# A change to a kernel

A Trainium2 kernel in Tile. Each change is traced through the code before it is run; then its result is given, and at the end why.

## The inputs

From the reference program:

~~~python
D_MODEL = 1024
BATCH = 1
SEQ = 512
DEPTH = 2
CHUNK = 64
HEAD_DIM = 64
SWA_HEADS = 8
SWA_KV_HEADS = 2
SWA_GROUP = SWA_HEADS // SWA_KV_HEADS
SWA_WINDOW = 128
SWA_WIN_CHUNKS = (SWA_WINDOW + CHUNK - 1) // CHUNK
RWKV_HEADS = 4
RWKV_W_RANK = 64
RWKV_A_RANK = 64
RWKV_G_RANK = 128
RWKV_GN_EPS = 64e-5
FOX_HEADS = 4
FOX_BLOCK = 128
DSA_HEADS = 4
IDX_HEADS = 4
IDX_DIM = 64
DSA_TOPK_MAX = 256
DSA_BLOCK = 128
D_FF = 2816
N_EXPERTS = 8
TOP_K = 2
D_FF_EXPERT = 1408
N_DENSE = (DEPTH + 1) // 2
N_MOE = DEPTH // 2
N_BRANCHES = 4
DN_ALPHA = (2 * DEPTH) ** 0.25
DN_BETA = (8 * DEPTH) ** -0.25
LN_EPS = 1e-5
ATTN_SCALE = HEAD_DIM ** -0.5
IDX_SCALE = IDX_DIM ** -0.5
IDX_W_SCALE = IDX_HEADS ** -0.5
SWA_Q = SWA_HEADS * HEAD_DIM
SWA_KV = SWA_KV_HEADS * HEAD_DIM
RWKV_W = RWKV_HEADS * HEAD_DIM
FOX_W = FOX_HEADS * HEAD_DIM
DSA_W = DSA_HEADS * HEAD_DIM
MIX_WIDTHS = (SWA_Q, RWKV_W, FOX_W, DSA_W)
MIX_WIDTH = SWA_Q + RWKV_W + FOX_W + DSA_W
D_IN = sum(IN_GROUPS)
~~~

The reference program's inputs, by name, type and shape:

~~~text
x: float32 [1, 512, 1024]
w_in: float32 [2, 1024, 7368]
swa_sinks: float32 [2, 8]
rwkv_mu: float32 [2, 1024]
rwkv_w0: float32 [2, 256]
rwkv_w_up: float32 [2, 64, 256]
rwkv_a0: float32 [2, 256]
rwkv_a_up: float32 [2, 64, 256]
rwkv_g_up: float32 [2, 128, 256]
rwkv_k_k: float32 [2, 256]
rwkv_k_a: float32 [2, 256]
rwkv_r_k: float32 [2, 4, 64]
rwkv_gn_g: float32 [2, 256]
rwkv_gn_b: float32 [2, 256]
fox_f_bias: float32 [2, 4]
gate_bias: float32 [2, 4, 1024]
w_branch: float32 [2, 1280, 1024]
w_out: float32 [2, 1024, 1024]
ln_g: float32 [2, 2, 1024]
ln_b: float32 [2, 2, 1024]
ffn_w1: float32 [1, 1024, 2816]
ffn_w3: float32 [1, 1024, 2816]
ffn_w2: float32 [1, 2816, 1024]
router_w: float32 [1, 1024, 8]
router_b: float32 [1, 8]
exp_w1: float32 [1, 8, 1024, 1408]
exp_w3: float32 [1, 8, 1024, 1408]
exp_w2: float32 [1, 8, 1408, 1024]
~~~

## The kernel

This version passes the check below. Parts that the changes do not touch are left out, as marked.

~~~python
import math
from contextlib import ExitStack
import numpy as np
import concourse.bass as bass
import concourse.tile as tile
from concourse import mybir
F32 = mybir.dt.float32
F32R = mybir.dt.float32r
BF16 = mybir.dt.bfloat16
I32 = mybir.dt.int32
AF = mybir.ActivationFunctionType
OP = mybir.AluOpType
AX = mybir.AxisListType
PSUM = bass.MemoryType.PSUM
P = 128
T = 512
D = 1024
KB = D // P
TB = T // P
FF = 2816
FB = FF // P
NE = 8
FE = 1408
EB = FE // P
C = 64
NCH = T // C
ALPHA = math.sqrt(2.0)
NEG = -1.0e30
REPL = -3.4e38
INADM = -3.0e38
SWA0, RWKV0, FOX0, DSA0, GATE0 = 0, 768, 1792, 2564, 3272
TAGS = dict(rw=26, qk=10, o=12, pt=7, v=4, x=8, lc=4)
WBUFS = (2, 3)
MBUFS = dict(wraw=4, whi=3, wlo=3)
NS = 160
NR = 3
HOT = 1000000
PTAGS = dict(mm=3, s=1, t=1, o=1, r=1, y=1)
VC_SWA, VC_FOX, VC_F, VC_DSA, VC_WI = 0, 128, 384, 388, 452
NVC = 456
# ... lines 41 to 47 stand in the diff
        self.pp = ctx.enter_context(tc.tile_pool(name="pp", bufs=2, space=PSUM))
        with tc.tile_pool(name="tmpc", bufs=1) as tp:
            self.consts(tp)
        self.scope = ctx.enter_context(ExitStack())
        self.vec = self.scope.enter_context(tc.tile_pool(name="vec", bufs=1))
        self.sp = self.scope.enter_context(tc.tile_pool(name="sp", bufs=2))
        self.rf = self.scope.enter_context(tc.tile_pool(name="rf", bufs=1))
    def tap(self, name, ap):
        if name in self.taps:
            self.nc.sync.dma_start(self.taps[name], ap)
    def ps(self, tag):
        return self.pp.tile([P, 512], F32, name="ps_" + tag, tag=tag, bufs=PTAGS[tag])
    def bt(self, tag, dt=F32):
        return self.rf.tile([P, T], dt, name="bt_" + tag, tag=tag, bufs=TAGS[tag])
    def raw(self):
        return self.wp.tile([P, 1024], F32, name="wraw", tag="wraw", bufs=WBUFS[0])
    def split(self, src, n, tag="w"):
        nc = self.nc
        hi = self.wp.tile([P, 1024], F32R, name="whi", tag="whi", bufs=WBUFS[1])
        lo = self.wp.tile([P, 1024], F32R, name="wlo", tag="wlo", bufs=WBUFS[1])
        shp = src.shape
        h, l = hi[:, :n], lo[:, :n]
# ... lines 70 to 72 left out
        with self.tc.high_priority():
            nc.scalar.copy(h, src)
            nc.vector.tensor_sub(l, src, h.bitcast(F32))
        return h, l
    def load_w(self, src, k, n):
        raw = self.raw()[:, :k * n].rearrange("p (k c) -> p k c", k=k)
        with self.tc.high_priority():
            self.nc.sync.dma_start(raw, src.rearrange("(k p) c -> p k c", p=P))
        return self.split(raw, k * n)
    def mm3(self, ps, wh, wl, xh, xl, start, stop):
        mm = self.nc.tensor.matmul
        mm(ps, wh, xh, start=start, stop=False)
        mm(ps, wh, xl, start=False, stop=False)
        mm(ps, wl, xh, start=False, stop=stop)
    def consts(self, tp):
# ... lines 88 to 90 left out
        nc.gpsimd.affine_select(self.ident, self.ident, pattern=[[1, P]], base=0, channel_multiplier=-1,
                                compare_op=OP.is_equal, fill=0.0)
# ... lines 93 to 100 left out
        nc.gpsimd.affine_select(self.m_causal, self.m_causal, pattern=[[-1, P]], base=0, channel_multiplier=1,
                                compare_op=OP.is_ge, fill=NEG)
        self.tri = cp.tile([P, P], F32, name="tri")
        nc.vector.memset(self.tri, 1.0)
        nc.gpsimd.affine_select(self.tri, self.tri, pattern=[[1, P]], base=0, channel_multiplier=-1,
                                compare_op=OP.is_ge, fill=0.0)
# ... lines 107 to 112 left out
        for half in range(2):
# ... lines 114 to 123 left out
        for par in range(2):
            for r in range(2):
                s = self.m_rw[64 * r:64 * r + 64, par, :]
                ac = 0 if par == 0 else 1
                for cb in range(2):
                    strict = cb == ac
                    sub = s[:, 64 * cb:64 * cb + 64]
                    nc.gpsimd.affine_select(sub, sub, pattern=[[1, 64]], base=-1 if strict else 0,
                                            channel_multiplier=-1, compare_op=OP.is_ge, fill=0.0)
# ... lines 133 to 144 left out
        nc.gpsimd.iota(ii, pattern=[[0, 1]], base=0, channel_multiplier=1)
        nc.gpsimd.iota(jj, pattern=[[1, 64]], base=0, channel_multiplier=0)
# ... lines 147 to 159 left out
        for l in range(6):
            nc.vector.tensor_scalar(t, jqf[:, 0, l], -1.0, 1.0, op0=OP.mult, op1=OP.add)
            nc.vector.tensor_scalar(t, t, iqf[:, 0, l:l + 1], None, op0=OP.mult)
            nc.vector.scalar_tensor_tensor(self.lev[:, l], jqf[:, 1, l], iqf[:, 1, l:l + 1], t,
                                           op0=OP.is_equal, op1=OP.mult)
        self.lev0t = cp.tile([P, 64], F32, name="lev0t")
        nc.vector.tensor_scalar(t, iqf[:, 0, 0:1].to_broadcast([P, 64]), -1.0, 1.0, op0=OP.mult, op1=OP.add)
        nc.vector.tensor_mul(t, t, jqf[:, 0, 0])
        nc.vector.scalar_tensor_tensor(self.lev0t, jqf[:, 1, 0], iqf[:, 1, 0:1], t, op0=OP.is_equal, op1=OP.mult)
# ... lines 169 to 173 left out
    def load_x(self, src):
        self.x = []
        for tb in range(TB):
            xt = [self.bt(self.xtag), self.bt(self.xtag)]
            for h in range(2):
                self.nc.sync.dma_start(xt[h], src[tb * P:(tb + 1) * P, h * 512:(h + 1) * 512])
            self.x.append(xt)
    def store_x(self, tb, dst):
        for h in range(2):
            self.nc.sync.dma_start(dst[tb * P:(tb + 1) * P, h * 512:(h + 1) * 512], self.x[tb][h])
    def new_xt(self):
        self.xh = self.xp.tile([P, KB, T], F32R, name="xh", tag="xh")
        self.xl = self.xp.tile([P, KB, T], F32R, name="xl", tag="xl")
    def transpose_x(self, tb, tags=("mm", "s")):
        nc = self.nc
        ts = slice(tb * P, (tb + 1) * P)
        for hf in range(2):
            pt = self.ps(tags[hf])
            for j in range(4):
                nc.tensor.transpose(pt[:, j * P:(j + 1) * P], self.x[tb][hf][:, j * P:(j + 1) * P], self.ident)
            p3 = pt.rearrange("p (a b) -> p a b", a=4)
            h = self.xh[:, hf * 4:hf * 4 + 4, ts]
            nc.scalar.copy(h, p3)
            nc.vector.tensor_sub(self.xl[:, hf * 4:hf * 4 + 4, ts], p3, h.bitcast(F32))
    def ln_consts(self, layer, which):
        nc = self.nc
        out = []
        for n in ("ln_g", "ln_b"):
            t = [self.bt(self.ctag), self.bt(self.ctag)]
            for h in range(2):
                nc.sync.dma_start(t[h], self.I[n][layer, which:which + 1, h * 512:(h + 1) * 512].to_broadcast([P, 512]))
            out.append(t)
        return out
    def stats(self, tb, half):
# ... lines 208 to 214 stand in the diff
        nc.vector.bn_aggr(mv, self.st[tb].rearrange("p a b -> p (a b)"))
# ... lines 216 to 221 stand in the diff
            nc.vector.scalar_tensor_tensor(x[h], x[h], rs, b[h], op0=OP.mult, op1=OP.add)
    def load_vecs(self, layer):
        nc, I = self.nc, self.I
        rows = self.bt("pt")[0:64, 0:P]
        self.vo = {}
        r = 0
        nc.vector.memset(rows, 0.0)
        for name, src in (("mu", I["rwkv_mu"][layer]), ("w0", I["rwkv_w0"][layer]), ("a0", I["rwkv_a0"][layer]),
                          ("k_k", I["rwkv_k_k"][layer]), ("k_a", I["rwkv_k_a"][layer]),
                          ("r_k", I["rwkv_r_k"][layer].rearrange("h d -> (h d)")),
                          ("gb", I["gate_bias"][layer].rearrange("i d -> (i d)"))):
            n = src.shape[0] // P
            nc.sync.dma_start(rows[r:r + n, :], src.rearrange("(n p) -> n p", p=P))
            self.vo[name] = r
            r += n
        pt = self.ps("r")
        nc.tensor.transpose(pt[:, 0:64], rows, self.ident[0:64, 0:64])
        self.V = self.vec.tile([P, 64], F32, name="V", tag="V")
        nc.vector.tensor_copy(self.V, pt[:, 0:64])
# ... lines 241 to 243 left out
        nc.vector.tensor_scalar(self.V1[:, m:m + 8], self.V[:, m:m + 8], -1.0, 1.0, op0=OP.mult, op1=OP.add)
        self.nsink = self.vec.tile([P, 8], F32, name="nsink", tag="nsink")
        nc.sync.dma_start(self.nsink, I["swa_sinks"][layer:layer + 1, :].to_broadcast([P, 8]))
        nc.vector.tensor_scalar(self.nsink, self.nsink, -1.0, None, op0=OP.mult)
        self.fb = self.vec.tile([P, 4], F32, name="fb", tag="fb")
        nc.sync.dma_start(self.fb, I["fox_f_bias"][layer:layer + 1, :].to_broadcast([P, 4]))
        self.gn = self.vec.tile([P, 2, 256], F32, name="gn", tag="gn")
        nc.sync.dma_start(self.gn[:, 0], I["rwkv_gn_g"][layer:layer + 1, :].to_broadcast([P, 256]))
        nc.sync.dma_start(self.gn[:, 1], I["rwkv_gn_b"][layer:layer + 1, :].to_broadcast([P, 256]))
        self.wa_up = self.vec.tile([P, 256], F32, name="wa_up", tag="wa_up")
        nc.sync.dma_start(self.wa_up[0:64], I["rwkv_w_up"][layer])
        nc.sync.dma_start(self.wa_up[64:128], I["rwkv_a_up"][layer])
        self.g_up = self.vec.tile([P, 256], F32, name="g_up", tag="g_up")
        nc.sync.dma_start(self.g_up, I["rwkv_g_up"][layer])
    def vcol(self, name, g, half=False):
        t = self.V1 if half else self.V
        return t[:, self.vo[name] + g:self.vo[name] + g + 1]
    def load_cols(self, layer, pieces):
        raw = self.raw().rearrange("p (k c) -> p k c", k=KB)
        o = 0
        with self.tc.high_priority():
            for c0, n in pieces:
                self.nc.sync.dma_start(raw[:, :, o:o + n],
                                       self.I["w_in"][layer, :, c0:c0 + n].rearrange("(k p) c -> p k c", p=P))
# ... lines 268 to 271 left out
        ps = self.ps("mm")
# ... lines 273 to 310 left out
    def v_proj(self, layer):
        nc, I = self.nc, self.I
        accs = [self.ps(t) for t in ("s", "t", "o", "mm")]
        w = I["w_in"][layer]
        for q in range(4):
            raw = self.raw()[:, :2 * NVC].rearrange("p (k c) -> p k c", k=2)
# ... lines 317 to 322 left out
            for kk in range(2):
                k = q * 2 + kk
                for tb in range(TB):
                    ts = slice(tb * P, (tb + 1) * P)
# ... lines 327 to 332 left out
        for tb in range(TB):
# ... lines 334 to 337 left out
    def attend(self, s3, nh, nk, nsink=None):
# ... lines 339 to 341 left out
        nm = mx[:, 2:2 + nh]
# ... lines 343 to 360 left out
        pt = self.ps("t")
# ... lines 362 to 370 left out
    def quad(self, b, nk, logits, kblocks, vcol, o, nsink=None):
# ... lines 372 to 391 left out
        ts = slice(b * P, (b + 1) * P)
        for g in range(2):
            self.put_o(o[g], ts, ot[:, g * P:(g + 1) * P])
    def new_o(self, key, tag="o"):
        self.o[key] = self.bt(tag, F32R), self.bt(tag, F32R)
        return self.o[key]
    def put_o(self, o, ts, ps):
        hi, lo = o
# ... lines 400 to 421 left out
        for tb in range(TB):
# ... lines 423 to 429 left out
        for off in (0, 32):
            nc.vector.tensor_sub(lf[:, :, off:off + 4], z[:, 0], z[:, 1])
        cps = self.ps("s")
        for tb in range(TB):
# ... lines 434 to 440 left out
        nc.scalar.activation(cx, cps, AF.Copy, scale=-8.0)
# ... lines 442 to 507 left out
    def rwkv_prep(self, g, r, k, wa, th, bonus):
# ... lines 509 to 517 left out
        for tb in range(TB):
# ... lines 519 to 526 left out
        for tb in range(TB):
# ... lines 528 to 531 left out
        ps = self.ps("r")
        nc.tensor.matmul(ps, self.wa_up[0:64, gs], th[0:64], start=True, stop=True)
        lw = self.bt("rw")
        nc.scalar.activation(lw, ps, AF.Tanh, scale=0.5, bias=self.vcol("w0", g, True))
        nc.vector.tensor_scalar(lw, lw, -0.5 * c, -0.5 * c, op0=OP.mult, op1=OP.add)
        ps = self.ps("r")
        nc.tensor.matmul(ps, self.wa_up[64:128, gs], wa[64:128], start=True, stop=True)
        a = self.bt("rw")
        nc.scalar.activation(a, ps, AF.Tanh, scale=0.5, bias=self.vcol("a0", g, True))
        nc.vector.tensor_scalar(a, a, 0.5, 0.5, op0=OP.mult, op1=OP.add)
        L, e_cur = self.bt("rw"), self.bt("rw")
        for tb in range(TB):
            ts = slice(tb * P, (tb + 1) * P)
# ... lines 545 to 549 left out
        nc.scalar.activation(e_neg, L, AF.Exp, scale=-1.0)
# ... lines 551 to 557 left out
        for q in range(2):
            for par in range(2):
                rows = slice(64 * par, 64 * par + 64)
                s0, s1 = (0, 1) if par == 0 else (1, 0)
                cs = slice(4 * q, 4 * q + 4)
# ... lines 563 to 566 left out
        for tb in range(TB):
# ... lines 568 to 571 left out
    def rwkv(self, layer, pr):
# ... lines 573 to 583 left out
        nc.scalar.activation(gl, gl, AF.Tanh, scale=0.5)
# ... lines 585 to 593 left out
        for tb in range(TB):
            ts = slice(tb * P, (tb + 1) * P)
# ... lines 596 to 600 left out
            for half in range(2):
                src = slice(64 * half, 64 * half + 64)
# ... lines 603 to 613 left out
        for c0 in (0, 4):
# ... lines 615 to 701 left out
            for tb in (c0 // 2, c0 // 2 + 1):
                yps = self.ps("y")
                for half in range(2):
                    ch = 2 * tb + half
                    yr = slice(64 * half, 64 * half + 64)
# ... lines 707 to 717 left out
                    for g in range(2):
                        for par in range(2):
                            rows = slice(64 * par, 64 * par + 64)
                            h = 2 * g + par
                            rs = ARt[g][ch // 4][:, ch % 4, 1 - par]
# ... lines 723 to 744 left out
                ts = slice(tb * P, (tb + 1) * P)
# ... lines 746 to 748 left out
                st = bp.tile([P, 4, 6], F32, name="gst", tag="gst", bufs=2)
                mv = bp.tile([P, 4, 2], F32, name="gmv", tag="gmv", bufs=2)
# ... lines 751 to 753 left out
                rs = bp.tile([P, 4], F32, name="grs", tag="grs", bufs=2)
# ... lines 755 to 776 left out
        ps = self.proj_b(layer, (GATE0 + i * D + c * P, P))
# ... lines 778 to 781 left out
    def merge(self, layer):
        tc, nc, I = self.tc, self.nc, self.I
# ... lines 784 to 792 left out
        for n, (name, i, nkb, r0) in enumerate(order):
            wb = I["w_branch"][layer, r0:r0 + nkb * P, :]
            oh = [self.o[(name, k)][0] for k in range(nkb)]
# ... lines 796 to 803 left out
                ps = self.ps("mm")
# ... lines 805 to 818 left out
        if layer == 1:
            self.scope.close()
            self.xtag, self.ctag = "x", "lc"
            self.sp = self.rf = self.ctx.enter_context(tc.tile_pool(name="mp", bufs=1))
        self.proj_a(lambda k0, nk, c0: I["w_out"][layer, k0 * P:(k0 + nk) * P, c0:c0 + 512], KB,
                    lambda k, ts: (mh[k][:, ts], ml[k][:, ts]), layer, 0)
    def proj_a(self, wsrc, nk, lhs, layer, which):
# ... lines 826 to 829 left out
        def mm(acc, k, tb, h, l):
            ah, al = lhs(k, slice(tb * P, (tb + 1) * P))
            nc.tensor.matmul(acc, ah, h, start=k == 0, stop=False)
            nc.tensor.matmul(acc, ah, l, start=False, stop=False)
            nc.tensor.matmul(acc, al, h, start=False, stop=k == nk - 1)
        def take(tb, half, acc):
            xs = self.x[tb][half]
            nc.vector.scalar_tensor_tensor(xs, xs, ALPHA, acc, op0=OP.mult, op1=OP.add)
            self.stats(tb, half)
        for half in range(2):
# ... lines 840 to 863 left out
        self.xsrc = self.xs[layer * 2 + which]
    def hot(self):
        return self.tc.high_priority(HOT)
# ... lines 867 to 871 left out
    def after(self, layer, which, tb):
        self.store_x(tb, self.xs[layer * 2 + which])
# ... lines 874 to 877 left out
        if f"x{layer}{which}_{tb}" in self.taps:
            for h in range(2):
                self.nc.sync.dma_start(self.taps[f"x{layer}{which}_{tb}"][:, h * 512:h * 512 + 512], self.x[tb][h])
    def hidden(self, w1, w3, nf):
        nc = self.nc
        gh, gl = [], []
        for f in range(nf):
                pss = []
                for w in (w1, w3):
                    h, l = self.load_w(w[:, f * P:(f + 1) * P], KB, P)
                    ps = self.ps("mm")
                    for k in range(KB):
                        self.mm3(ps, h[:, k], l[:, k], self.xh[:, k], self.xl[:, k], k == 0, k == KB - 1)
                    pss.append(ps)
                s = self.bt("pt")
                nc.scalar.activation(s, pss[0], AF.Silu)
                nc.vector.tensor_mul(s, s, pss[1])
                a, b = [self.bt("rw" if i < 26 else "qk" if i < 36 else "o", F32R) for i in (2 * f, 2 * f + 1)]
                nc.scalar.copy(a, s)
                nc.vector.tensor_sub(b, s, a.bitcast(F32))
                gh.append(a)
                gl.append(b)
        return gh, gl
    def ffn(self):
        I = self.I
        gh, gl = self.hidden(I["ffn_w1"][0], I["ffn_w3"][0], FB)
        self.proj_a(lambda k0, nk, c0: I["ffn_w2"][0, k0 * P:(k0 + nk) * P, c0:c0 + 512], FB,
                    lambda k, ts: (gh[k][:, ts], gl[k][:, ts]), 0, 1)
    def moe_raw(self):
        i = self.nraw = getattr(self, "nraw", -1) + 1
        return self.alt("wraw", i, WBUFS[0], F32)
    def alt(self, tag, i, nb, dt):
        n = nb + MBUFS[tag]
# ... lines 911 to 921 stand in the diff
            nc.vector.tensor_sub(lo[:, :n], src, hi[:, :n].bitcast(F32))
        return hi, lo
    def route_begin(self):
        nc, I, mp = self.nc, self.I, self.rf
        self.rw = mp.tile([P, KB, NE], F32, name="rwt")
        nc.sync.dma_start(self.rw, I["router_w"][0].rearrange("(k p) e -> p k e", p=P))
        self.rb = mp.tile([P, NE], F32, name="rb")
        nc.sync.dma_start(self.rb, I["router_b"][0:1, :].to_broadcast([P, NE]))
        it = lambda name, shape, pat, base, cm: (mp.tile([P] + shape, F32, name=name), pat, base, cm)
        self.num = {}
        for name, n, pat, base, cm in (("e", NE, [[1, NE]], 0, 0), ("s", NS, [[1, NS]], 0, 0),
                                       ("t", TB, [[P, TB]], 0, 1)):
            t = mp.tile([P, n], F32, name="num_" + name)
            nc.gpsimd.iota(t, pattern=pat, base=base, channel_multiplier=cm, allow_small_or_imprecise_dtypes=True)
            self.num[name] = t
        new = lambda name, shape: mp.tile([P] + shape, F32, name=name)
        self.tris = mp.tile([P, P], BF16, name="tris")
        nc.vector.memset(self.tris, 1.0)
        nc.gpsimd.affine_select(self.tris, self.tris, pattern=[[1, P]], base=-1, channel_multiplier=-1,
                                compare_op=OP.is_ge, fill=0.0)
        self.ones2 = mp.tile([P, P], BF16, name="ones2")
# ... lines 943 to 949 stand in the diff
                       allow_small_or_imprecise_dtypes=True)
        self.top = new("top", [TB, 8])
        self.idx = mp.tile([P, TB, 8], mybir.dt.uint32, name="idx")
        self.idf = new("idf", [TB, 2])
        self.oh = new("oh", [2, TB, NE])
        self.M = mp.tile([P, TB, NE], BF16, name="M")
        self.cum = new("cum", [TB, NE])
        self.rank = new("rank", [TB, NE])
    def route_tb(self, tb):
        nc, mp = self.nc, self.rf
        xT = mp.tile([P, KB, P], F32, name="xT", tag="xg", bufs=2)
        for hf in range(2):
            pt = self.ps("mm")
            for j in range(4):
                nc.tensor.transpose(pt[:, j * P:(j + 1) * P], self.x[tb][hf][:, j * P:(j + 1) * P], self.ident)
            p3 = pt.rearrange("p (a b) -> p a b", a=4)
            (nc.vector.tensor_copy if hf else nc.scalar.copy)(xT[:, hf * 4:hf * 4 + 4], p3)
        ps = self.ps("r")
        for k in range(KB):
            nc.tensor.matmul(ps[:, 0:NE], xT[:, k], self.rw[:, k], start=k == 0, stop=k == KB - 1)
        lg = mp.tile([P, NE], F32, name="lg", tag="lg", bufs=2)
        nc.vector.tensor_add(lg, ps[:, 0:NE], self.rb)
        nc.vector.max(self.top[:, tb], lg)
        nc.vector.max_index(self.idx[:, tb], self.top[:, tb], lg)
        nc.vector.tensor_copy(self.idf[:, tb], self.idx[:, tb, 0:2])
        for j in range(2):
            nc.vector.tensor_scalar(self.oh[:, j, tb], self.num["e"], self.idf[:, tb, j:j + 1], None, op0=OP.is_equal)
        nc.vector.tensor_add(self.M[:, tb], self.oh[:, 0, tb], self.oh[:, 1, tb])
        ps = self.ps("y")
        for b in range(tb + 1):
            nc.tensor.matmul(ps[:, 0:NE], self.tris if b == tb else self.ones2, self.M[:, b], start=b == 0, stop=b == tb)
        nc.vector.tensor_copy(self.cum[:, tb], ps[:, 0:NE])
        nc.vector.scalar_tensor_tensor(self.rank[:, tb], ps[:, 0:NE], 1.0, self.M[:, tb], op0=OP.add, op1=OP.mult)
    def dispatch(self):
        nc, mp = self.nc, self.rf
# ... lines 985 to 991 stand in the diff
        for e in range(NE):
            oh = mp.tile([P, TB, NS], BF16, name="ohs", tag="ohs", bufs=3)
            for tb in range(TB):
                nc.vector.tensor_scalar(oh[:, tb], self.sb, self.rank[:, tb, e:e + 1], None, op0=OP.is_equal)
            for tb in range(TB):
                nc.tensor.matmul(p2[:, e], oh[:, tb, 0:P], self.pb[:, tb], start=tb == 0, stop=tb == TB - 1,
                                 skip_group_check=True)
            r = 32 * (e % 4)
            for tb in range(TB):
                nc.tensor.matmul(p2[r:r + 32, 8 + e // 4], oh[:, tb, P:NS], self.pb[:, tb], start=tb == 0,
                                 stop=tb == TB - 1, skip_group_check=True)
            if e == 0:
                number(0, 1)
                self.tokens(0)
            if e == 3:
                number(1, 4)
                number(8, 9)
                self.more_tokens(0)
# ... lines 1010 to 1015 stand in the diff
                                          in_offset=bass.IndirectOffsetOnAxis(ap=col, axis=0))
        return t
    def tokens(self, e):
        nc = self.nc
        g = self.gather(self.xsrc, self.tok[:, e:e + 1], "xg")
        self.turn_rows(g, e % 2)
    def turn_rows(self, g, i):
        nc = self.nc
        for hf in range(2):
            pt = self.ps("ry"[hf])
            for j in range(4):
                nc.tensor.transpose(pt[:, j * P:(j + 1) * P], g[:, (hf * 4 + j) * P:(hf * 4 + j + 1) * P], self.ident)
            p3 = pt.rearrange("p (a b) -> p a b", a=4)
            h = self.xe[:, i, 0, hf * 4:hf * 4 + 4]
            nc.scalar.copy(h, p3)
            nc.vector.tensor_sub(self.xe[:, i, 1, hf * 4:hf * 4 + 4], p3, h.bitcast(F32))
    def more_tokens(self, q):
        nc = self.nc
        g = self.gather(self.xsrc, self.tok[:, 8 + q:9 + q], "xo")
        self.xo = self.rf.tile([P, KB, P], F32, name="xo", tag="xo", bufs=1)
        for hf in range(2):
            pt = self.ps("ry"[hf])
            for j in range(4):
                nc.tensor.transpose(pt[:, j * P:(j + 1) * P], g[:, (hf * 4 + j) * P:(hf * 4 + j + 1) * P], self.ident)
            p3 = pt.rearrange("p (a b) -> p a b", a=4)
            (nc.vector.tensor_copy if hf else nc.scalar.copy)(self.xo[:, hf * 4:hf * 4 + 4], p3)
    def triple(self):
        i = self.ntr = getattr(self, "ntr", -1) + 1
        return [self.ps(t) for t in (("mm", "mm", "mm") if i % 2 == 0 else ("s", "t", "o"))]
    def mm3x(self, ps, ah, al, wh, wl, start, stop):
        mm = self.nc.tensor.matmul
# ... lines 1047 to 1068 stand in the diff
                    mm(ps[:, :n], xh[:, k], a, start=k == 0, stop=False)
                    mm(ps[:, :n], xh[:, k], b, start=False, stop=False)
                    mm(ps[:, :n], xl[:, k], a, start=False, stop=k == KB - 1)
                raws.append(r3)
            for i in range(2):
                for j in range(2):
                    q = 32 * (2 * i + j)
                    mm(po[q:q + 32, :n], self.xo[:, k0 + i, r:r + 32], raws[j][:, i], start=k0 == 0,
                       stop=k0 == KB - 2, skip_group_check=True)
        g = self.rf.tile([P, 512], F32, name="g", tag="g", bufs=3)
        with self.tc.high_priority():
            nc.scalar.activation(g[:, :n], pa[:, :n], AF.Silu)
            nc.vector.tensor_mul(g[:, :n], g[:, :n], pb[:, :n])
            go = self.rf.tile([P, 512], F32, name="go", tag="go", bufs=2)
            nc.scalar.copy(go[:, :n], po[:, :n])
        return g, go, c, n
    def turn_main(self, g, c, n, gt):
        nc = self.nc
        nb = n // P
        pt = self.ps("r")
        for j in range(nb):
            nc.tensor.transpose(pt[:, j * P:(j + 1) * P], g[:, j * P:(j + 1) * P], self.ident)
        p3 = pt[:, :n].rearrange("p (a b) -> p a b", a=nb)
        h = gt[:, 0, c * 4:c * 4 + nb]
        with self.tc.high_priority():
            nc.scalar.copy(h, p3)
            nc.vector.tensor_sub(gt[:, 1, c * 4:c * 4 + nb], p3, h.bitcast(F32))
    def turn(self, st):
        nc = self.nc
        g, go, c, n = st
        nb = n // P
        gt, gto = self.gT
        self.turn_main(g, c, n, gt)
        pt = self.ps("y")
        for j in range(nb):
            nc.tensor.matmul(pt[:, j * 64:(j + 1) * 64], go[:, j * P:(j + 1) * P], self.ident64, start=True, stop=True)
        p3 = pt[:, :nb * 64].rearrange("p (a b) -> p a b", a=nb)
        o = gto[:, c * 4:c * 4 + nb]
        with self.tc.high_priority():
            nc.scalar.activation(o, p3[:, :, 0:32], AF.Silu)
            nc.vector.tensor_mul(o, o, p3[:, :, 32:64])
    def new_gT(self):
        self.gT = (self.rf.tile([P, 2, EB, P], F32R, name="gt", tag="gt", bufs=2),
                   self.rf.tile([P, EB, 32], F32, name="gto", tag="gto", bufs=2))
    def down(self, e, gT):
        nc, I = self.nc, self.I
        mm = nc.tensor.matmul
        gt, gto = gT
        p0, p1, po = self.triple()
        for f0 in range(0, EB, 2):
            fs = range(f0, min(EB, f0 + 2))
            raws = []
            for f in fs:
                raw = self.moe_raw()
                with self.tc.high_priority():
                    nc.sync.dma_start(raw, I["exp_w2"][0, e, f * P:(f + 1) * P, :])
                h, l = self.moe_split(raw)
                for hf, ps in enumerate((p0, p1)):
                    a, b = h[:, hf * 512:(hf + 1) * 512], l[:, hf * 512:(hf + 1) * 512]
                    mm(ps, gt[:, 0, f], a, start=f == 0, stop=False)
                    mm(ps, gt[:, 0, f], b, start=False, stop=False)
                    mm(ps, gt[:, 1, f], a, start=False, stop=f == EB - 1)
                raws.append(raw)
            for f, raw in zip(fs, raws):
                for hf in range(2):
# ... lines 1134 to 1139 stand in the diff
            nc.scalar.copy(y[:, 0:512], p0)
            nc.vector.tensor_copy(y[:, 512:], p1)
            nc.gpsimd.dma_start(self.Y[e * P:(e + 1) * P, :], y)
            nc.scalar.copy(yo, po)
        return yo
    def down_more(self, e, yo):
        nc = self.nc
        ps = self.ps("y")
# ... lines 1148 to 1154 stand in the diff
        tc, nc, I, mp = self.tc, self.nc, self.I, self.rf
        mm = nc.tensor.matmul
        new = lambda name, shape, dt=F32: mp.tile([P] + shape, dt, name=name)
        nt = NE * NR
        ps = self.ps("r")
        for b in range(TB):
            mm(ps[:, 0:NE], self.ones2, self.M[:, b], start=b == 0, stop=b == TB - 1)
        cnt = new("cnt", [NE])
        nc.vector.tensor_copy(cnt, ps[:, 0:NE])
        mx = new("cmax", [1])
        nc.vector.tensor_reduce(mx, cnt, op=OP.max, axis=AX.X)
        mxi = new("cmaxi", [1], I32)
        nc.vector.tensor_copy(mxi, mx)
        most = nc.values_load(mxi[0:1, 0:1], min_val=0, max_val=T)
        with tc.If(most > NS):
            num = mp.tile([P, T], F32, name="num_f", tag="g", bufs=3)
            nc.gpsimd.iota(num, pattern=[[1, T]], base=0, channel_multiplier=0, allow_small_or_imprecise_dtypes=True)
            need = new("need", [NE, NR])
            for j in range(NR):
                nc.vector.tensor_scalar(need[:, :, j], cnt, float(-NS - P * j), None, op0=OP.add)
            nc.vector.tensor_scalar(need, need, 0.0, None, op0=OP.max)
            needi = new("needi", [NE, NR], I32)
            nc.vector.tensor_copy(needi, need)
            d_need = dp.tile([1, nt], I32, name="d_need")
            nc.sync.dma_start(d_need, needi[0:1].rearrange("p e j -> p (e j)"))
            tk = self.ps("y")
            for e in range(NE):
                for j in range(NR):
                    oh = mp.tile([P, TB, P], F32, name="ohr", tag="go", bufs=2)
                    nc.vector.scalar_tensor_tensor(oh[:, :, 0:P], num[:, None, 0:P].to_broadcast([P, TB, P]),
                                                   float(1 + NS + P * j),
                                                   self.rank[:, :, e:e + 1].to_broadcast([P, TB, P]), op0=OP.add,
                                                   op1=OP.is_equal)
                    q = e * NR + j
                    for b in range(TB):
                        mm(tk[:, q:q + 1], oh[:, b, 0:P], self.num["t"][:, b:b + 1], start=b == 0, stop=False,
                           skip_group_check=True)
                        mm(tk[:, q:q + 1], oh[:, b, 0:P], self.ones, start=False, stop=b == TB - 1,
                           skip_group_check=True)
            tf = new("tf", [nt])
            nc.vector.tensor_scalar(tf, tk[:, 0:nt], -1.0, None, op0=OP.add)
            t0 = new("t0", [nt])
            nc.vector.tensor_scalar(t0, tf, 0.0, None, op0=OP.max)
            ti = new("ti", [nt], I32)
            nc.vector.tensor_copy(ti, t0)
            d_tf = dp.tile([nt, P], F32, name="d_tf")
# ... lines 1201 to 1219 left out
    def rest_tile(self, e, q, d_tf, d_ti, d_cw, num):
        tc, nc, I, mp = self.tc, self.nc, self.I, self.rf
        mm = nc.tensor.matmul
        new = lambda name, shape, dt=F32: mp.tile([P] + shape, dt, name=name)
        tf, ti, cw = new("q_tf", [1]), new("q_ti", [1], I32), new("q_cw", [TB])
        nc.sync.dma_start(tf, d_tf[bass.ds(q, 1), :].rearrange("o p -> p o"))
        nc.sync.dma_start(ti, d_ti[bass.ds(q, 1), :].rearrange("o p -> p o"))
        nc.sync.dma_start(cw, d_cw[bass.ds(e, 1)].rearrange("o p b -> p (o b)"))
        self.turn_rows(self.gather(self.xsrc, ti, "xg"), 0)
        xh, xl = self.xe[:, 0, 0], self.xe[:, 0, 1]
        gt = mp.tile([P, 2, EB, P], F32R, name="gt", tag="gt", bufs=2)
        for c in range(3):
            n = min(512, FE - c * 512)
            cs = slice(c * 512, c * 512 + n)
            pa, pb, _ = self.triple()
            for w, ps in ((I["exp_w1"], pa), (I["exp_w3"], pb)):
                for k0 in range(0, KB, 2):
                    raw = self.moe_raw()[:, :2 * n]
                    for i in range(2):
                        k = k0 + i
                        nc.sync.dma_start(raw[:, i * n:(i + 1) * n],
                                          w[0, bass.ds(e, 1), k * P:(k + 1) * P, cs].rearrange("o p c -> p (o c)"))
                    h, l = self.moe_split(raw)
                    for i in range(2):
                        k = k0 + i
                        a, b = h[:, i * n:(i + 1) * n], l[:, i * n:(i + 1) * n]
                        self.mm3x(ps[:, :n], xh[:, k], xl[:, k], a, b, k == 0, k == KB - 1)
            g = mp.tile([P, 512], F32, name="g", tag="g", bufs=3)
            nc.scalar.activation(g[:, :n], pa[:, :n], AF.Silu)
            nc.vector.tensor_mul(g[:, :n], g[:, :n], pb[:, :n])
            self.turn_main(g, c, n, gt)
        p0, p1, _ = self.triple()
        for f in range(EB):
            raw = self.moe_raw()
            nc.sync.dma_start(raw, I["exp_w2"][0, bass.ds(e, 1), f * P:(f + 1) * P, :].rearrange("o p c -> p (o c)"))
            h, l = self.moe_split(raw)
            for hf, ps in enumerate((p0, p1)):
                hs = slice(hf * 512, (hf + 1) * 512)
                self.mm3x(ps, gt[:, 0, f], gt[:, 1, f], h[:, hs], l[:, hs], f == 0, f == EB - 1)
        y = mp.tile([P, D], F32, name="yr", tag="yr", bufs=2)
        nc.scalar.copy(y[:, 0:512], p0)
        nc.vector.tensor_copy(y[:, 512:], p1)
        oh = mp.tile([P, T], F32, name="go", tag="go", bufs=2)
        nc.vector.tensor_scalar(oh, num, tf, None, op0=OP.is_equal)
        for b in range(TB):
            for hf in range(2):
                ps = self.ps("ry"[hf])
                mm(ps, oh[:, b * P:(b + 1) * P], y[:, hf * 512:(hf + 1) * 512], start=True, stop=True)
                xs = self.x[b][hf]
                nc.vector.scalar_tensor_tensor(xs, ps, cw[:, b:b + 1], xs, op0=OP.mult, op1=OP.add)
    def slots(self):
# ... lines 1271 to 1290 stand in the diff
        wt = self.wt = new("wt", [TB, 2])
        top = self.top
        nc.vector.tensor_sub(wt[:, :, 1], top[:, :, 1], top[:, :, 0])
        nc.scalar.activation(wt[:, :, 1], wt[:, :, 1], AF.Exp)
        nc.vector.tensor_scalar(wt[:, :, 0], wt[:, :, 1], 1.0, None, op0=OP.add)
        nc.vector.reciprocal(wt[:, :, 0], wt[:, :, 0])
# ... lines 1297 to 1302 stand in the diff
        with self.hot():
            self.dispatch()
# ... lines 1305 to 1313 stand in the diff
            if e + 1 < NE:
                self.tokens(e + 1)
            for c in (1, 2):
                st = self.up(e, c)
                if c == 1:
                    if e > 0:
                        self.down_more(e - 1, yo)
                    self.turn(st)
            last = st
            if e == 3:
# ... lines 1324 to 1354 stand in the diff
        for tb in range(TB):
            n.transpose_x(tb)
        n.mixer(0)
        if stage < 2:
            return
        n.ffn()
        if stage < 3:
            return
        n.mixer(1)
        n.moe(dp)
_INS = ["x", "w_in", "swa_sinks", "rwkv_mu", "rwkv_w0", "rwkv_w_up", "rwkv_a0", "rwkv_a_up", "rwkv_g_up", "rwkv_k_k",
        "rwkv_k_a", "rwkv_r_k", "rwkv_gn_g", "rwkv_gn_b", "fox_f_bias", "gate_bias", "w_branch", "w_out", "ln_g",
        "ln_b", "ffn_w1", "ffn_w3", "ffn_w2", "router_w", "router_b", "exp_w1", "exp_w3", "exp_w2"]
def kernel(**inputs):
    import concourse.bacc as bacc
    from concourse.bass_utils import run_bass_kernel_spmd
    nc = bacc.Bacc("TRN2", target_bir_lowering=False, num_devices=1)
    arrays, args = {}, {}
# ... lines 1373 to 1376 left out
    out = nc.dram_tensor("out_0_dram", (1, T, D), F32, kind="ExternalOutput").ap()
# ... lines 1378 to 1381 left out
~~~

## The check

Each version is built for the chip and then run in the instruction-level simulator with its race detector on. The run must end, and the outputs must be finite and agree with the reference within bounds. A version can fail by a data race, a semaphore race, a deadlock, NaN or inf, wrong values, a read of memory that it has not written, or a refusal by the build. The simulator fills memory that was never written with NaN and refuses most reads of bytes that still belong to an earlier tile. Tile gives a tile its slot at its first write; tiles of one tag take their slots in the order in which the code first writes them, while other ready work may be reordered; a deadlock over slots is found when the kernel is built.

## Change 1, to the kernel above

~~~diff
--- before.py
+++ after.py
@@ -41,7 +41,7 @@
 class Net:
     def __init__(self, tc, I, out, ctx, taps=None):
         self.tc, self.nc, self.I, self.out, self.taps = tc, tc.nc, I, out, taps or {}
-        self.ctx, self.xtag, self.ctag, self.st = ctx, "pt", "v", {}
+        self.ctx, self.xtag, self.ctag, self.st, self.pre = ctx, "pt", "v", {}, {}
         self.const = ctx.enter_context(tc.tile_pool(name="const", bufs=1))
         self.xp = ctx.enter_context(tc.tile_pool(name="xp", bufs=1))
         self.wp = ctx.enter_context(tc.tile_pool(name="wp", bufs=2))
@@ -208,7 +208,7 @@
         if half == 0:
             self.st[tb] = self.sp.tile([P, 2, 6], F32, name="bst", tag="bst", bufs=4)
         self.nc.vector.bn_stats(self.st[tb][:, half], self.x[tb][half])
-    def layer_norm(self, tb, g, b):
+    def layer_norm(self, tb, g, b, spread=False):
         nc = self.nc
         x = self.x[tb]
         mv = self.sp.tile([P, 2], F32, name="mv", tag="mv", bufs=2)
@@ -216,6 +216,14 @@
         rs = self.sp.tile([P, 1], F32, name="rs", tag="rs", bufs=2)
         nc.vector.tensor_scalar(rs, mv[:, 1:2], 1e-5, None, op0=OP.add)
         nc.gpsimd.tensor_tensor(rs, rs, self.mhalf[:, 0:1], op=OP.pow)
+        if spread:
+            nm = self.sp.tile([P, 1], F32, name="nm", tag="nm", bufs=2)
+            nc.vector.scalar_tensor_tensor(nm, mv[:, 0:1], -1.0, rs, op0=OP.mult, op1=OP.mult)
+            for h in range(2):
+                nc.scalar.activation(x[h], x[h], AF.Identity, scale=rs, bias=nm)
+                nc.vector.tensor_mul(x[h], x[h], g[h])
+                nc.gpsimd.tensor_add(x[h], x[h], b[h])
+            return
         for h in range(2):
             nc.vector.scalar_tensor_tensor(x[h], x[h], mv[:, 0:1], g[h], op0=OP.subtract, op1=OP.mult)
         for h in range(2):
@@ -911,11 +919,12 @@
         if i % n < nb:
             return self.wp.tile([P, 1024], dt, name=tag, tag=tag, bufs=nb)
         return self.rf.tile([P, 1024], dt, name="m" + tag, tag="m" + tag, bufs=MBUFS[tag])
-    def moe_split(self, src):
-        nc = self.nc
-        i = self.nsp = getattr(self, "nsp", -1) + 1
-        hi = self.alt("whi", i, WBUFS[1], F32R)
-        lo = self.alt("wlo", i, WBUFS[1], F32R)
+    def moe_split(self, src, hi=None, lo=None):
+        nc = self.nc
+        if hi is None:
+            i = self.nsp = getattr(self, "nsp", -1) + 1
+            hi = self.alt("whi", i, WBUFS[1], F32R)
+            lo = self.alt("wlo", i, WBUFS[1], F32R)
         n = src.shape[-1]
         with self.tc.high_priority():
             nc.scalar.copy(hi[:, :n], src)
@@ -943,7 +952,8 @@
         nc.vector.memset(self.ones2, 1.0)
         self.sb = mp.tile([P, NS], BF16, name="num_sb")
         nc.vector.tensor_scalar(self.sb, self.num["s"], 1.0, None, op0=OP.add)
-        self.pb = mp.tile([P, TB, 2], BF16, name="num_pb")
+        self.pb = mp.tile([P, TB, 3], BF16, name="num_pb")
+        nc.vector.memset(self.pb[:, :, 2], 1.0)
         nc.gpsimd.iota(self.pb[:, :, 0], pattern=[[0, TB]], base=0, channel_multiplier=1,
                        allow_small_or_imprecise_dtypes=True)
         nc.gpsimd.iota(self.pb[:, :, 1], pattern=[[1, TB]], base=0, channel_multiplier=0,
@@ -985,7 +995,8 @@
         ps = self.ps("o")
         self.tok = mp.tile([P, 10], I32, name="tok")
         tf = mp.tile([P, 10], F32, name="tok_f")
-        p2 = ps[:, 0:20].rearrange("p (e j) -> p e j", j=2)
+        self.own = mp.tile([P, 10], F32, name="own")
+        p2 = ps[:, 0:30].rearrange("p (e j) -> p e j", j=3)
         def number(a, b):
             nc.vector.tensor_scalar(tf[:, a:b], p2[:, a:b, 1], float(P), None, op0=OP.mult)
             nc.vector.tensor_add(self.tok[:, a:b], tf[:, a:b], p2[:, a:b, 0])
@@ -1010,6 +1021,8 @@
             if e == 7:
                 number(4, 8)
                 number(9, 10)
+        nc.vector.tensor_scalar(tf, p2[:, :, 2], -1.0, None, op0=OP.add)
+        nc.vector.tensor_add(self.own, tf, self.tok)
     def gather(self, src, col, name):
         t = self.rf.tile([P, D], F32, name=name, tag="xg", bufs=2)
         self.nc.gpsimd.indirect_dma_start(out=t, out_offset=None, in_=src,
@@ -1047,22 +1060,37 @@
         mm(ps, ah, wh, start=start, stop=False)
         mm(ps, ah, wl, start=False, stop=False)
         mm(ps, al, wh, start=False, stop=stop)
+    def load_up(self, e, c, k0, j, raw=None):
+        key = (e, c, k0, j)
+        if key not in self.pre:
+            n = min(512, FE - c * 512)
+            raw = (raw or self.moe_raw())[:, :2 * n]
+            w = self.I[("exp_w1", "exp_w3")[j]][0, e, k0 * P:(k0 + 2) * P, c * 512:c * 512 + n]
+            with self.tc.high_priority():
+                self.nc.sync.dma_start(raw.rearrange("p (k c) -> p k c", k=2), w.rearrange("(k p) c -> p k c", p=P))
+            return raw, None
+        return self.pre.pop(key)
+    def preload(self, n):
+        mp = self.rf
+        for i in range(n):
+            k0, j = i // 2 * 2, i % 2
+            raw, hi, lo = [mp.tile([P, 1024], F32 if t == "wraw" else F32R, name="m" + t, tag="m" + t, bufs=MBUFS[t])
+                           for t in ("wraw", "whi", "wlo")]
+            raw, _ = self.load_up(0, 0, k0, j, raw)
+            self.pre[(0, 0, k0, j)] = raw, self.moe_split(raw, hi, lo)
     def up(self, e, c):
         nc, I = self.nc, self.I
         mm = nc.tensor.matmul
         n = min(512, FE - c * 512)
-        cs = slice(c * 512, c * 512 + n)
         pa, pb, po = self.triple()
         r = 32 * (e % 4)
         xh, xl = self.xe[:, e % 2, 0], self.xe[:, e % 2, 1]
         for k0 in range(0, KB, 2):
             raws = []
-            for j, (w, ps) in enumerate(((I["exp_w1"], pa), (I["exp_w3"], pb))):
-                raw = self.moe_raw()[:, :2 * n]
+            for j, ps in enumerate((pa, pb)):
+                raw, hl = self.load_up(e, c, k0, j)
                 r3 = raw.rearrange("p (k c) -> p k c", k=2)
-                with self.tc.high_priority():
-                    nc.sync.dma_start(r3, w[0, e, k0 * P:(k0 + 2) * P, cs].rearrange("(k p) c -> p k c", p=P))
-                h, l = self.moe_split(raw)
+                h, l = hl or self.moe_split(raw)
                 for i in range(2):
                     k = k0 + i
                     a, b = h[:, i * n:(i + 1) * n], l[:, i * n:(i + 1) * n]
@@ -1134,6 +1162,8 @@
                     q = 32 * (2 * (f % 2) + hf)
                     mm(po[q:q + 32], gto[:, f], raw[:, hf * 512:(hf + 1) * 512], start=f < 2, stop=f >= EB - 2,
                        skip_group_check=True)
+        if e == NE - 1:
+            return p0, p1, po
         y = self.rf.tile([P, D], F32, name="yr", tag="yr", bufs=2)
         yo = self.rf.tile([P, 512], F32, name="yo", tag="yo", bufs=1)
         with self.tc.high_priority():
@@ -1148,7 +1178,7 @@
         nc.tensor.matmul(ps[0:64], self.ident64, yo, start=True, stop=True)
         ys = self.rf.tile([64, 512], F32, name="ys", tag="ys", bufs=2)
         nc.vector.tensor_copy(ys, ps[0:64])
-        r = NE * P + 32 * e
+        r = (NE - 1) * P + 32 * e
         for hf in range(2):
             nc.gpsimd.dma_start(self.Y[r:r + 32, hf * 512:(hf + 1) * 512], ys[32 * hf:32 * hf + 32])
     def rest(self, dp):
@@ -1271,20 +1301,23 @@
         nc, mp = self.nc, self.rf
         new = lambda name, shape: mp.tile([P] + shape, F32, name=name)
         off = new("off", [NE])
-        nc.vector.tensor_scalar(off, self.num["e"], 32.0 - P, float(NE * P - P), op0=OP.mult, op1=OP.add)
+        nc.vector.tensor_scalar(off, self.num["e"], 32.0 - P, float((NE - 2) * P), op0=OP.mult, op1=OP.add)
         s = new("slot", [TB, NE])
         t = new("slot_t", [TB, NE])
+        keep = new("keep", [TB, NE])
         bc = lambda a: a[:, None].to_broadcast([P, TB, NE])
+        nc.vector.tensor_scalar(keep, self.cum, float(NS), None, op0=OP.is_lt)
+        nc.vector.memset(keep[:, :, NE - 1:NE], 0.0)
         nc.vector.scalar_tensor_tensor(s, bc(self.num["e"]), float(P), self.cum, op0=OP.mult, op1=OP.add)
         nc.vector.scalar_tensor_tensor(t, self.cum, float(P), bc(off), op0=OP.is_ge, op1=OP.mult)
         nc.vector.tensor_add(s, s, t)
-        nc.vector.scalar_tensor_tensor(s, self.cum, float(NS), s, op0=OP.is_lt, op1=OP.mult)
+        nc.vector.tensor_mul(s, s, keep)
         sf = new("slot_f", [2, TB])
         kp = new("slot_k", [2, TB])
         for j in range(2):
             nc.vector.tensor_mul(t, self.oh[:, j], s)
             nc.vector.tensor_reduce(sf[:, j], t, op=OP.add, axis=AX.X)
-            nc.vector.scalar_tensor_tensor(t, self.cum, float(NS), self.oh[:, j], op0=OP.is_lt, op1=OP.mult)
+            nc.vector.tensor_mul(t, self.oh[:, j], keep)
             nc.vector.tensor_reduce(kp[:, j], t, op=OP.add, axis=AX.X)
         self.slot = mp.tile([P, 2, TB], I32, name="slot_i")
         nc.vector.tensor_copy(self.slot, sf)
@@ -1297,6 +1330,59 @@
         nc.vector.tensor_mul(wt[:, :, 1], wt[:, :, 1], wt[:, :, 0])
         self.wk = new("wk", [TB, 2])
         nc.vector.tensor_mul(self.wk, wt, kp.rearrange("p j t -> p t j"))
+        self.wl = new("wl", [TB])
+        t2 = new("wl2", [TB])
+        nc.vector.tensor_mul(self.wl, self.oh[:, 0, :, NE - 1], wt[:, :, 0])
+        nc.vector.tensor_mul(t2, self.oh[:, 1, :, NE - 1], wt[:, :, 1])
+        nc.vector.tensor_add(self.wl, self.wl, t2)
+    def take_rows(self):
+        nc = self.nc
+        for tb in range(TB):
+            for j in range(2):
+                t = self.gather(self.Y, self.slot[:, j, tb:tb + 1], "yg")
+                for half in range(2):
+                    xs = self.x[tb][half]
+                    nc.vector.scalar_tensor_tensor(xs, t[:, half * 512:(half + 1) * 512], self.wk[:, tb, j:j + 1], xs,
+                                                   op0=OP.mult, op1=OP.add)
+    def last_begin(self):
+        nc, mp = self.nc, self.rf
+        num = mp.tile([P, T], F32, name="num_t", tag="go", bufs=2)
+        nc.gpsimd.iota(num, pattern=[[1, T]], base=0, channel_multiplier=0, allow_small_or_imprecise_dtypes=True)
+        ido = mp.tile([P, 2], F32, name="ido")
+        nc.vector.memset(ido, -1.0)
+        for h in range(2):
+            for i in range(2):
+                r = 32 * (2 * i + h)
+                nc.vector.tensor_copy(ido[r:r + 32, h:h + 1], self.own[96:128, 9:10])
+        self.ohl = []
+        for n, col in enumerate((self.own[:, NE - 1:NE], ido[:, 0:1], ido[:, 1:2])):
+            t = mp.tile([P, T], F32R, name="ohl", tag="g", bufs=3)
+            nc.vector.tensor_scalar(t, num, col, None, op0=OP.is_equal)
+            self.ohl.append(t)
+    def last(self, pss, g, b):
+        nc, mp = self.nc, self.rf
+        mm = nc.tensor.matmul
+        hl = []
+        for n, ps in enumerate(pss):
+            t = mp.tile([P, 2, 512], F32R, name="yl", tag="xg" if n == 2 else "yr", bufs=2)
+            nc.scalar.copy(t[:, 0], ps)
+            nc.vector.tensor_sub(t[:, 1], ps, t[:, 0].bitcast(F32))
+            hl.append(t)
+        tags = ("r", "y", "s", "t", "o", "mm", "mm", "mm")
+        for tb in range(TB):
+            ts = slice(tb * P, (tb + 1) * P)
+            for half in range(2):
+                ps = self.ps(tags[tb * 2 + half])
+                a, o = self.ohl[0][:, ts], self.ohl[1 + half][:, ts]
+                mm(ps, a, hl[half][:, 0], start=True, stop=False)
+                mm(ps, a, hl[half][:, 1], start=False, stop=False)
+                mm(ps, o, hl[2][:, 0], start=False, stop=False)
+                mm(ps, o, hl[2][:, 1], start=False, stop=True)
+                xs = self.x[tb][half]
+                nc.vector.scalar_tensor_tensor(xs, ps, self.wl[:, tb:tb + 1], xs, op0=OP.mult, op1=OP.add)
+                self.stats(tb, half)
+            self.layer_norm(tb, g, b, spread=True)
+            self.store_x(tb, self.out)
     def moe(self, dp):
         nc, I, mp = self.nc, self.I, self.rf
         self.xe = self.xp.tile([P, 2, 2, KB, P], F32R, name="xe", tag="xh")
@@ -1305,9 +1391,11 @@
         for tb in range(TB):
             for half in range(2):
                 nc.scalar.mul(self.x[tb][half], self.x[tb][half], ALPHA)
+        self.slots()
+        self.preload(2)
+        self.rest(dp)
         self.new_gT()
         st = self.up(0, 0)
-        self.slots()
         for e in range(NE):
             gT = self.gT
             self.turn(st)
@@ -1324,31 +1412,22 @@
                 self.more_tokens(1)
             if e + 1 < NE:
                 st = self.up(e + 1, 0)
+            else:
+                self.take_rows()
+                g, b = self.ln_consts(1, 1)
             self.turn(last)
+            if e == NE - 1:
+                self.last_begin()
             yo = self.down(e, gT)
-            self.new_gT()
-        self.down_more(NE - 1, yo)
-        self.rest(dp)
-        g, b = self.ln_consts(1, 1)
-        for tb in range(TB):
-            for j in range(2):
-                t = self.moe_raw()
-                nc.gpsimd.indirect_dma_start(out=t, out_offset=None, in_=self.Y,
-                                             in_offset=bass.IndirectOffsetOnAxis(ap=self.slot[:, j, tb:tb + 1], axis=0))
-                for half in range(2):
-                    xs = self.x[tb][half]
-                    nc.vector.scalar_tensor_tensor(xs, t[:, half * 512:(half + 1) * 512], self.wk[:, tb, j:j + 1], xs,
-                                                   op0=OP.mult, op1=OP.add)
-                    if j:
-                        self.stats(tb, half)
-            self.layer_norm(tb, g, b)
-            self.store_x(tb, self.out)
+            if e + 1 < NE:
+                self.new_gT()
+        self.last(yo, g, b)
 def build(tc, I, out, taps=None, stage=99):
     with ExitStack() as ctx:
         n = Net(tc, I, out, ctx, taps)
         dp = ctx.enter_context(tc.tile_pool(name="dp", bufs=1, space=bass.MemoryType.DRAM))
         n.xs = [dp.tile([T, D], F32, name=f"xs{i}") for i in range(3)]
-        n.Y = dp.tile([NE * NS, D], F32, name="Y")
+        n.Y = dp.tile([(NE - 1) * NS, D], F32, name="Y")
         n.xsrc = I["x"][0]
         n.load_x(n.xsrc)
         n.new_xt()
~~~

### Trace

1. Hunks in order.
- `__init__`: adds the dict `self.pre`.
- `layer_norm`: new `spread` path; tile `nm` (tag nm, 2 bufs); ScalarE, VectorE and GpSimd in place on `x[h]`.
- `moe_split`: accepts given `hi`, `lo`.
- `route_begin`: `pb` becomes [P,4,3], column 2 set to ones.
- `dispatch`: `p2` covers 30 columns of the "o" bank; new `own` [P,10].
- End of `dispatch`: `tf` rewritten, `own = tf + tok`.
- `load_up`, `preload`, `up`: two weight pieces loaded early into tags mwraw (4), mwhi (3), mwlo (3).
- `down`: e=7 returns `p0, p1, po` still in PSUM.
- `down_more`: row base 896.
- `slots`: `off` constant 768, mask `keep`, weight `wl`.
- New `take_rows` (tag xg), `last_begin` (tags go, g; `ido`), `last` (tags yr, xg; all PSUM tags).
- `moe`: `slots`, `preload(2)`, `rest` move before the expert loop; `Y` shrinks to 7·160 = 1120 rows.

2. `p2` and `own`. Expert e writes columns 3e..3e+2. Columns 24..29 hold the overflow groups on partitions 32·(e%4). Each group's four matmuls run consecutively with start at tb=0, so a later start clears bits only and leaves finished data. Column 8 gets four quadrants from e=0..3 and column 9 from e=4..7, so `p2[:, :, 2]` is fully written when the last two lines read it. Column 2 is 1 for a filled slot and 0 for an empty one. `own` is then tok for filled and 0−1 = −1 for empty. `tok` is I32 and below 512, so it converts exactly. All ten columns of `tok` are numbered by e=7. The fill `memset(self.pb[:, :, 2], 1.0)` is a strided bf16 SBUF write at element alignment, which is legal.

3. Does `slots` read anything early? It reads `cum`, `oh`, `top` and `num["e"]`, all written in `route_begin` and `route_tb`. `rest` already used `M` and `rank` from there, and `dispatch` reads `rank` before this point. `wt` now exists before `rest`. Closed by those writers.

4. Y rows. off = −96e + 768; slot = 128e + cum + off = 768 + 32e + cum for cum ≥ 128. For e=0, cum=128 this is 896, equal to r = 896. For e=6, cum=159 it is 1119, the last row of 1120. Main rows run 0..895. For e=7 `keep` is 0, so the slot is row 0 with `wk` 0, and row 0 is finite from expert 0. `down(6)` ran in trip 6 and `down_more(6, yo)` runs at c==1 of trip 7, both before `take_rows`. All 1120 rows are written before the gathers.

5. Preload against the `If`. `preload(2)` takes (k0,j) = (0,0), (0,1): 2 of 4 mwraw, 2 of 3 mwhi and mwlo. They stay live until `up(0,0)`, after the block. Can the block starve? Inside `rest_tile`, `alt` rotates raws over 2 wp slots plus mwraw (2 free), and hi/lo over 3 wp slots plus mwhi (1 free). Three consecutive mwhi tiles share one slot. Each is released after its own matmuls, which need that hi, lo and `xe` or, for `exp_w2`, `gt`. The `raw` is released after its split. No tile waits on a later one, so the chain serialises and no cycle forms. Whether the builder accepts a tag partly held across an `If` rests on no printed line; the Trainium skill does not say.

6. `rest` before the experts. `rest_tile` calls `turn_rows(..., 0)` and overwrites `xe[:, 0]`, which `tokens(0)` filled in `dispatch` for `up(0,0)`. This would give wrong values if a tile ran. It runs only when `most > NS`: 1024 assignments over 8 experts average 128, and 160 lies about three spreads above. The lines 1201 to 1219 that end the block are left out, so whether they refill `xe` is not visible. A possible fault, dependent on data. The additions into `x` come after `nc.scalar.mul(..., ALPHA)`, which is the right order. `xg` tiles of `dispatch` are released by their transposes before the block, and `xo` has its own tag.

7. `up` with the preload. `self.pre.pop(key)` returns `raw` and `(h, l)`; `hl or ...` takes the tuple. n=512, so `raw[:, :1024]` matches the split. In `load_up`, `raw or self.moe_raw()` tests the truth of a tile object. That is Python behaviour of a class not printed. The raws of k0=0 are read by the `po` matmuls, then freed.

8. Slots in trip 7. Tag g (3 bufs): c=0 is freed by `turn(st)`, c=1 by its turn, c=2 by `turn(last)`. All precede `last_begin`, so three `ohl` tiles fit. Tag go (2 bufs): `num` takes a slot freed by those turns and is released after the three compares. Tag xg (2 bufs): eight gathers, each freed by two VectorE updates, then `hl[2]` of 2·512·4 = 4096 bytes, the size of [P, D] fp32. Tag yr: two tiles of 4096 bytes in 2 bufs, with the earlier `y` freed by its DMA. Tag lc: four constants in 4 bufs. No `new_gT` follows the last expert. New space is a few hundred bytes.

9. PSUM in `last`. `down(7)` holds either mm×3 or s,t,o. The three are evacuated into `hl` by instructions that need only the yr and xg slots of step 8. The eight accumulators r, y, s, t, o, mm×3 then each find a freed bank. Each group has four matmuls, start first, stop last, full bank. The ScalarE copy and VectorE subtract read one bank, and the subtract depends on `t[:, 0]`, so they are ordered. `po` has all four quadrants written: q = 0, 32, 64, 96, start at f=0,1.

10. Scatter values. `po` quadrant 2·(f%2)+hf holds half hf, parity f%2. `ido` column h is filled at r = 32·(2i+h): h=0 rows 0, 64; h=1 rows 32, 96. This matches, and the matmul sums both parities. Overflow owners of e=7 sit at `own[96:128, 9:10]`, since 32·(7%4) = 96 and 8 + 7//4 = 9. The copies move 32 partitions from quadrant 3 to an aligned quadrant with one input, so the two-input start rule is not touched. −1 matches no value of `num`. Empty slots computed token 0 and are finite, times 0. `ohl` is 0/1, exact in F32R, and both matmul operands are F32R. `wl` picks the weight for expert 7. Tokens ranked past 160 get a zero row here and belong to `rest`.

11. Spread norm. Identity gives x·rs − mean·rs, then ·g, then +b, the same formula. `rs` and `nm` are fp32 [P,1] SBUF pointers. The GpSimd add has SBUF operands only. `scalar_tensor_tensor(nm, ...)` has both inputs at partition 0. `stats` runs after the last update of each half, and Tile orders the in-place chain and `store_x` on the same tile. Neighbouring GpSimd `pow` and adds work on their own partitions.

12. Removed block. It carried `down_more(7)`, `rest`, the gathers into raw tiles and `stats`. Each has a replacement traced above, and no hand-written wait goes with it.

13. Weighing. No fault is certain on every schedule. The possible ones are the `xe[:, 0]` overwrite if an expert exceeds 160 tokens, then a build objection to tags held across the `If`. The riskiest new access is the gather from the smaller `Y` in `take_rows`, closed by `r = (NE - 1) * P + 32 * e` with `down_more(e - 1, yo)` before it. The version is expected to pass.

Verdict before the run: it passes the check (chance of passing: 62 in 100).

### Result

The version deadlocked.

~~~text
DeadlockException: Deadlock detected!
Tile mwraw_14055 (needed by I-13681, BassTileConditionalBlock from kernel.py::1199) is waiting for a slot of tag 'mwraw' (without tag= or offset=, a tile's tag is its name) of pool 'mp' (bufs=4); only 2 of that tag's slots are held (by mwraw_13644, mwraw_13650), but this control-flow block can't start until as many are free as its body uses.
If the tiles on a line above must be live at the same time, raise bufs= for their tag or give some of them another tag.
  line 1457, in kernel: with tile.TileContext(nc) as tc:
~~~

## Trying a fix

The conditional block cannot start: its body needs slots of `mwraw`, and two of the four are held by `mwraw_13644` and `mwraw_13650`. They are the raws of `preload(2)`, written before `rest(dp)` and released only by `up(0, 0)` behind the block. Through `alt`, `rest_tile` cycles two `wraw` tiles and four `mwraw` tiles, so the body counts on all four. Step 5 let it run on the remainder, but the block reserves its slots first. `mwhi` and `mwlo`, two of three held, stand alike. The move of `preload(2)` ahead of `rest` set this off. The block must use other slots while `self.pre` is filled; choosing them in `alt` keeps the early load. Step 6's overwrite of `xe[:, 0]` has the same origin; `xe[:, 1]` is still unused there.

~~~diff
--- before.py
+++ after.py
@@ -917,5 +917,5 @@
     def alt(self, tag, i, nb, dt):
         n = nb + MBUFS[tag]
-        if i % n < nb:
+        if self.pre or i % n < nb:
             return self.wp.tile([P, 1024], dt, name=tag, tag=tag, bufs=nb)
         return self.rf.tile([P, 1024], dt, name="m" + tag, tag="m" + tag, bufs=MBUFS[tag])
@@ -1256,6 +1256,6 @@
         nc.sync.dma_start(ti, d_ti[bass.ds(q, 1), :].rearrange("o p -> p o"))
         nc.sync.dma_start(cw, d_cw[bass.ds(e, 1)].rearrange("o p b -> p (o b)"))
-        self.turn_rows(self.gather(self.xsrc, ti, "xg"), 0)
-        xh, xl = self.xe[:, 0, 0], self.xe[:, 0, 1]
+        self.turn_rows(self.gather(self.xsrc, ti, "xg"), 1)
+        xh, xl = self.xe[:, 1, 0], self.xe[:, 1, 1]
         gt = mp.tile([P, 2, EB, P], F32R, name="gt", tag="gt", bufs=2)
         for c in range(3):
~~~

While `self.pre` is filled, `alt` gives `rest_tile` only the `wp` slots: two raws and three each of hi and lo, each released by its own split or matmuls. The preload keeps its `m` slots, and `up(0, 0)` empties `self.pre` before any other piece is allocated. No space is added. `tokens(1)` fills `xe[:, 1]` only after the block. The remaining risk is a left-out line of `rest` or a later fault in the new tail that the deadlock hid. Chance of passing: 77 in 100.

The patched version passed the check.

The run confirms that the block starts once `alt` keeps its body on the `wp` tags, not the move to `xe[:, 1]`, which no run tested alone (not run on a chip). The patch cures the fault; the body gives up its `m` slots. "The move of `preload(2)` ahead of `rest`" is false: `self.preload(2)` is a new line, and `self.rest(dp)` is the one that moved; that move alone brings step 6's overwrite. "The block must use other slots" is too strict: the message also offers another tag for some of the tiles.

## Why change 1 failed

The rule comes from the message: a control-flow block cannot start until as many slots of a tag are free as its body uses. Holders that the body does not use, that are released only behind the block, and that leave it fewer slots than it uses, therefore stop it, whatever the data. Before the change, `rest` ran after the last expert, when no later code still had to read an `mwraw` tile written ahead of the block.

On a chip. The build stops while the instructions are being ordered, so no program exists and nothing reaches a chip.

The trace in hindsight. Step 5 reached the place and counted the held slots correctly: 2 of 4 `mwraw` and 2 of 3 `mwhi` and `mwlo`. It went wrong at "No tile waits on a later one, so the chain serialises and no cycle forms." This assumed that the body gets slots tile by tile, as straight-line code does. A Tile `If` is scheduled as one unit, and the step never set the body's demand at entry against the free slots.

The printed code gave both sides: `if i % n < nb` with n = 6 puts four consecutive raws on `mwraw`, and `up(0, 0)` stands behind the block. `mwhi` and `mwlo`, with one free slot each, likely fail alike; no run shows it, since the patched version takes all three tags out of the body.

The step left the builder's view open, yet step 13 said "No fault is certain on every schedule", which is false. It also ranked the build objection, met first and independent of data, below the data-dependent overwrite of step 6. No run shown is known to enter that branch. Step 1 is wrong in that `slots`, `preload(2)` and `rest` "move before the expert loop": only `rest` does, since `preload(2)` is new and `slots` already stood before the loop, behind `up(0, 0)`.

To carry over. When, after a change, a control-flow block such as `tc.If` stands between a tile's first write and its last read, list the tags that the body allocates and compare the body's use with the slots free at entry. A shared tag whose holders are released only after the block can deadlock the build even though part of its slots are free.
